# A change to a kernel

A Trainium2 kernel in raw Bass. Each change is traced through the code before it is run; then its result is given, and at the end why.

## The inputs

From the reference program:

~~~python
D_MODEL = 1024
BATCH = 1
SEQ = 256
DEPTH = 2
GRID_W = 64
CTX_LEN = 256
D_CONV = 512
CONV_K = 31
D_SSD = 512
SSD_HEADDIM = 64
SSD_HEADS = D_SSD // SSD_HEADDIM
SSD_GROUPS = 2
SSD_STATE = 128
SSD_CONV_K = 5
SSD_CHUNK = 128
D_BC = SSD_GROUPS * SSD_STATE
D_XBC = D_SSD + 2 * D_BC
D_MIX = D_CONV + D_SSD
D_IN = 2 * D_CONV + D_SSD + D_XBC + 2 * SSD_HEADS
MOE_GROUPS = 4
MOE_PER_GROUP = 4
N_EXPERTS = MOE_GROUPS * MOE_PER_GROUP
MOE_TOPK = 2
EXPERT_FF = 256
RMS_EPS = 1e-6
LN_EPS = 1e-5
DEPTH_2 = 4
CHUNK = 64
N_MIXERS = 3
EPS = 1e-6
N_FOX = (DEPTH_2 + 2) // 3
N_S5 = (DEPTH_2 + 1) // 3
N_POOL = DEPTH_2 // 3
FOX_HEADS = 16
FOX_HEAD_DIM = D_MODEL // FOX_HEADS
Q_BLOCK = 128
FOX_IN = 3 * D_MODEL + FOX_HEADS
FORGET_BIAS_CENTER = 3.0
S5_GROUP = 16
S5_GROUPS = D_MODEL // S5_GROUP
S5_STATE = 64
S5_DT_MIN = 1e-3
S5_DT_MAX = 1e-1
POOL_WINDOWS = (2, 4, 8, 16)
POOL_GROUPS = len(POOL_WINDOWS)
POOL_WIDTH = D_MODEL // POOL_GROUPS
F32 = jnp.float32
def setup_inputs(seed=0):
    out = dict(first_inputs(seed))
    for name, value in second_inputs(seed + 1).items():
        if name != "x":
            out[name + "_2"] = value
    return out
def setup_inputs(seed=0):
    import zlib
    import numpy as np
    out = dict(_drawn_inputs(seed))
    spreads = {}
    factors = {'g_mix': 3.019,
     'conv_ln_g': 5.606,
     'conv_ln_b': 5.427,
     'ssd_conv_b': 7.797,
     'd_skip': 64.0,
     'ssd_norm_g': 8.363,
     'b_router_group': 39.857,
     'b_router_expert': 27.828,
     's5_a_re_2': 64.0,
     's5_b_re_2': 2.92,
     's5_b_im_2': 2.849,
     's5_c_re_2': 2.9,
     's5_c_im_2': 2.858,
     'pool_b_2': 8.0,
     'g_ffn': 4.906,
     'conv_b': 2.727}
    for name, (base, spread) in spreads.items():
        noise = np.random.default_rng([zlib.crc32(name.encode()), seed]).standard_normal(out[name].shape)
        drawn = base * np.exp(spread * noise) if base else spread * noise
        out[name] = jnp.asarray(drawn.astype(out[name].dtype))
    for name, factor in factors.items():
        out[name] = (out[name] * factor).astype(out[name].dtype)
    return out
~~~

## The kernel

This version passes the check below. Parts that the changes do not touch are left out, as marked.

~~~python
import math
from contextlib import ExitStack
import numpy as np
import concourse.bass as bass
import concourse.mybir as mybir
ALU = mybir.AluOpType
ACT = mybir.ActivationFunctionType
AX = mybir.AxisListType
F32 = mybir.dt.float32
BF16 = mybir.dt.bfloat16
F32R = mybir.dt.float32r
I32 = mybir.dt.int32
P = 128
D = 1024
KC = D // P
T = 256
TB = T // P
GRID_W = 64
ROWS = T // GRID_W
DEPTH = 2
TAPS = 31
HALF = TAPS // 2
STAPS = 5
HEADS = 8
HD = 64
EXPERTS = 16
# ... lines 27 to 32 stand in the diff
S5_LEVELS = 8
BATCH = 4
POOLS = 4
RING = 4
HIGH = 2
TCOLS = 2 * P
TILE = KC * TCOLS
# ... lines 40 to 59 left out
for _n, _s in VEC_SHAPES:
    VEC_AT[_n] = (_at, _s)
# ... lines 62 to 68 stand in the diff
    CON_AT[_n] = (_at, _s)
    _at += int(np.prod(_s))
NCON = _at
def const_arrays():
    i = np.arange(P)
    up = (i[:, None] <= i[None, :]).astype(np.float32)
    lo = (i[:, None] >= i[None, :]).astype(np.float32)
    one = np.ones((P, P), np.float32)
    c = {
        "ident": np.eye(P, dtype=np.float32),
# ... lines 79 to 84 stand in the diff
    }
    con = np.concatenate([c[n].reshape(P, -1) for n, _ in CONSTS], 1).astype(np.float32)
# ... lines 87 to 89 left out
    return con, masks.astype(mybir.dt.np(BF16)), np.ascontiguousarray(pool)
ADA_TILES = 6 * D // TCOLS
# ... lines 92 to 98 stand in the diff
        plan += [(("win", l), WIN_TILES, WIN_TILES * l)]
# ... lines 100 to 106 stand in the diff
        elif i == 1:
            plan += [(("s5in", i), HALF_D, 0), (("glu", i), 2 * HALF_D, 0)]
# ... lines 109 to 113 left out
TILE_AT, SPLIT_AT, DOWN_AT = {}, {}, {}
SPLIT, SHARED, DOWNS = [], [], 0
_at = 0
for _n, _k, _ in PLAN:
    TILE_AT[_n], SPLIT_AT[_n] = _at, len(SPLIT)
    for _i in range(_k):
# ... lines 120 to 126 stand in the diff
def shared(c):
    return SHARED[c] > (SHARED[c - 1] if c else 0)
def program(nc, dram, out, known):
    ctx = ExitStack()
    seen, count, sems = {}, {}, {}
    def sem(name):
        if name not in sems:
            sems[name] = ctx.enter_context(nc.semaphore(name))
            count[name] = 0
        return sems[name]
    def done(name, key=None, by=1):
        s = sem(name)
        count[name] += by
        seen[name, key] = count[name]
        return s, by
    def at(name, key=None):
        return sem(name), known.get((name, key), 1)
    def loop_base(name, key, total):
        sem(name)
        seen[name, key] = count[name]
        count[name] += total
        return seen[name, key]
    def base(name, key):
        sem(name)
        return known.get((name, key), 0)
    with ctx:
        def sb(name, shape, dt=F32):
            return ctx.enter_context(nc.sbuf_tensor(name, [P] + list(shape), dt))
# ... lines 155 to 159 left out
        high = [sb(f"high{i}", [TILE]) for i in range(HIGH)]
        dring, dring_r = zip(*(shared_sb(f"dring{i}", [D]) for i in range(RING)))
        dhigh = [sb(f"dhigh{i}", [D]) for i in range(HIGH)]
# ... lines 163 to 166 left out
        HT, HT_r = shared_sb("HT", [KC, 2 * T])
        MIX, MIX_r = shared_sb("MIX", [KC, 2 * T])
        wide = sb("wide", [4160])
        border, border_r = shared_sb("border", [3176])
        zs_b = sb("zs_b", [4 * 2 * T])
        ssdb, ssdb_r = shared_sb("ssdb", [KC * 2 * T])
        sig = sb("sig", [2, 2 * T])
# ... lines 174 to 180 left out
        aneg = sb("aneg", [2, 16])
        nacum = sb("nacum", [TB, 16])
# ... lines 183 to 189 stand in the diff
            o, s = VEC_AT[name]
            x = vec[:, o:o + int(np.prod(s))]
            return x if len(s) == 1 else x.rearrange("p (a b) -> p a b", a=s[0])
        def k(name):
            o, s = CON_AT[name]
            return con[:, o:o + int(np.prod(s))]
        identb, mask_f, mask_b, zeros = msk[:, 0:P], msk[:, P:2 * P], msk[:, 2 * P:3 * P], msk[:, 3 * P:]
        ident = k("ident")
        def view(buf, off, *shape):
            x = buf[:, off:off + int(np.prod(shape))]
            names = "abcd"[:len(shape)]
            if len(shape) == 1:
                return x
            return x.rearrange(f"p ({' '.join(names)}) -> p {' '.join(names)}",
                               **dict(zip(names[:-1], shape[:-1])))
# ... lines 205 to 211 left out
        dec_f0, dec_f1 = view(wide, 0, 2, T), view(wide, 512, 2, P)
        dec_b1, dec_b0 = view(wide, 768, 2, T), view(wide, 1280, 2, P)
# ... lines 214 to 220 stand in the diff
        xtok, btok = view(ssdb, 0, TB, 512), view(ssdb, 1024, TB, 2, P)
# ... lines 222 to 246 left out
        counts = view(border, 0, POOLS, T)
# ... lines 248 to 253 stand in the diff
            nc.tensor.wait_ge(sem("low_pool"), c + 1 + RING * g)
            return r(high[c % HIGH][:]), r(ring_r[SPLIT[c] % RING][:])
        def make_low(eng, engine, c, g=0):
            if engine == "dve" and not shared(c):
                return
            cut = TILE // 2 if shared(c) else 0
            at_ = slice(0, cut) if engine == "dve" else slice(cut, TILE)
            w, h = ring[SPLIT[c] % RING][:, at_], high[c % HIGH][:, at_]
            eng.wait_ge(sem("high"), c + 1 + RING * g)
            low = r(ring_r[SPLIT[c] % RING][:, at_])
            eng.tensor_tensor(low, w, h, ALU.subtract).then_inc(sem(f"low_{engine}"), 1)
        def make_down_low(eng, engine, d, g=0):
            at_ = slice(0, D // 2) if engine == "dve" else slice(D // 2, D)
            w, h = dring[d % RING][:, at_], dhigh[d % HIGH][:, at_]
            eng.wait_ge(sem("down_high"), d + 1 + RING * g)
            low = r(dring_r[d % RING][:, at_])
            eng.tensor_tensor(low, w, h, ALU.subtract).then_inc(sem(f"down_low_{engine}"), 1)
        def slices_loop(eng, slices, one, apart=0):
# ... lines 272 to 274 left out
            with eng.Fori(apart, turns) as g:
                for j in range(RING):
# ... lines 277 to 282 stand in the diff
                if t >= RING:
                    sp.wait_ge(sem("tile_free"), t - RING + 1 + RING * g)
                sp.dma_start(ring[t % RING][:], src).then_inc(sem(f"tile_loaded{t % RING}"), 16)
            def load_down(d, src, g=0):
# ... lines 287 to 293 stand in the diff
                    d0 = DOWN_AT[name]
# ... lines 295 to 315 left out
        def _(pool):
# ... lines 317 to 322 left out
            def swiglu(name, slices):
                c0, d0 = SPLIT_AT[name], DOWN_AT[name]
                def one(j, g):
                    if c0 + j + 2 < len(SPLIT):
                        make_low(pool, "pool", c0 + j + 2, g)
                    if j + 1 < slices:
# ... lines 329 to 334 stand in the diff
                for n in range(S5_LEVELS):
# ... lines 336 to 348 left out
            def clear_wide(key, after):
                pool.wait_ge(*after)
                nc.gpsimd.memset(wide[:], 0.0).then_inc(*done("wide_zero", key))
            nc.gpsimd.memset(border[:], 0.0).then_inc(*done("border_zero", 0))
            make_low(pool, "pool", 0)
            make_low(pool, "pool", 1)
# ... lines 355 to 362 stand in the diff
            tiles(("foxin", 0))
# ... lines 364 to 370 left out
            tiles(("foxout", 0))
            swiglu(("ffn", 0), FFN_SLICES)
            pool.wait_ge(*at("x_ready", (("ffn", 0), KC - 1)))
            pool.dma_start(bblk, dram["s5_b"]).then_inc(*done("s5_loaded", 0, 16))
            pool.dma_start(cT, dram["s5_c"]).then_inc(*done("s5_loaded", 1, 16))
            tiles(("s5in", 1))
# ... lines 377 to 380 left out
            tiles(("glu", 1))
# ... lines 382 to 386 left out
            tiles(("foxin", 3))
            tiles(("foxout", 3))
            swiglu(("ffn", 3), FFN_SLICES)
        mm = nc.tensor.matmul
        @block.tensor
        def _(pe):
            def mm3(o, a, b, first, last, **kw):
                mm(o, a[0], b[0], start=first, stop=last and bool(kw), **kw)
                mm(o, a[0], b[1], start=False, stop=last and bool(kw), **kw)
                return mm(o, a[1], b[0], start=False, stop=last, **kw)
# ... lines 397 to 412 left out
                    i.then_inc(sem("tile_free"), 1)
# ... lines 414 to 539 left out
            def wout(l, tok):
                groups = [(lambda bank: bank[:, 0:tok.stop], by_column(HT_r, MIX_r, tok, j % 2)) for j in range(KC)]
                project(("wout", l), groups, [0, 1, 2, 3], lambda c: at("mixed", (l, c)),
                        lambda j: at("res_dve", (("wout", l), j)))
            def router(l, blocks):
# ... lines 545 to 564 stand in the diff
                for c in range(KC):
                    pe.wait_ge(*ready(c))
                def gate_up(j, g):
                    wh, wl = low_ready(c0 + j, g)
                    for m in range(2):
                        for c in range(KC):
                            a = slice(c * TCOLS + m * P, c * TCOLS + m * P + P)
                            i = mm3(ps[4 + j % 2][:, m * T:m * T + T], (wh[:, a], wl[:, a]), (r(xh(c)), r(xl(c))),
                                    c == 0, c == KC - 1)
                    i.then_inc(sem("tile_free"), 1)
                def down(j, g):
                    d = d0 + j
                    pe.wait_ge(sem("down_low_dve"), d + 1 + RING * g)
                    pe.wait_ge(sem("down_low_pool"), d + 1 + RING * g)
                    pe.wait_ge(sem("hidden"), hid0 + j + 1 + RING * g)
                    dh, dl = r(dhigh[d % HIGH][:]), r(dring_r[d % RING][:])
# ... lines 581 to 584 left out
                    i.then_inc(sem("down_free"), 1)
# ... lines 586 to 716 left out
                nc.tensor.sem_inc(sem("tile_free"), 1)
# ... lines 718 to 720 left out
            pe.wait_ge(sem("vec_loaded"), 16 * 2)
            for l in range(DEPTH):
                both, last = slice(0, 2 * T), l == DEPTH - 1
# ... lines 724 to 736 left out
                mean4(("ssd_ms", l), lambda c: sq[:, 4 + c, tok], 6, tok, lambda c: at("ssd_sq", l))
# ... lines 738 to 747 stand in the diff
                mean_square(name, slice(0, T))
# ... lines 749 to 758 left out
        act_fn = nc.scalar.activation
        @block.scalar
        def _(act):
# ... lines 762 to 769 left out
            def make_high(c, g=0):
                if c >= len(SPLIT):
                    return
                t = SPLIT[c]
                act.wait_ge(sem(f"tile_loaded{t % RING}"), 16 * (t // RING + 1) + 16 * g)
                if c >= HIGH:
                    act.wait_ge(sem("tile_free"), SPLIT[c - HIGH] + 1 + RING * g)
                nc.scalar.copy(r(high[c % HIGH][:]), ring[t % RING][:]).then_inc(sem("high"), 1)
            def make_down_high(d, g=0):
                act.wait_ge(sem(f"down_loaded{d % RING}"), 16 * (d // RING + 1) + 16 * g)
                if d >= HIGH or not isinstance(g, int):
                    act.wait_ge(sem("down_free"), d - HIGH + 1 + RING * g)
                nc.scalar.copy(r(dhigh[d % HIGH][:]), dring[d % RING][:]).then_inc(sem("down_high"), 1)
            def ada(l):
                for j in range(ADA_TILES):
                    act.wait_ge(sem("tile_free"), TILE_AT["ada", l] + j + 1)
# ... lines 786 to 789 left out
                        act.wait_ge(sem("vec_loaded"), 32)
# ... lines 791 to 881 left out
            def mixer_norms(l, tok):
# ... lines 883 to 887 left out
                act_fn(rms[:, tok], ps[7][:, tok], ACT.Sqrt, bias=k("eps5")).then_inc(*done("ln_root", l))
                act.wait_ge(*at("mean4", ("ssd_ms", l)))
                act.wait_ge(*at("ln_rstd", l))
                act_fn(rms[:, tok], ps[6][:, tok], ACT.Sqrt, bias=k("eps6")).then_inc(*done("ssd_root", l))
# ... lines 892 to 896 left out
                for c in range(KC):
                    if c >= 4:
                        act.wait_ge(*at("ssd_out", (l, c - 4)))
                    nc.scalar.copy(r(HT_r[:, c, tok]), MIX[:, c, tok]).then_inc(*done("mix_high", (l, c)))
            def router(l):
# ... lines 902 to 912 stand in the diff
                def one(j, g):
                    act.wait_ge(sem("tile_free"), t0 + j + 1 + RING * g)
                    act_fn(gact[:, j % 2, :], ps[4 + j % 2][:, 0:T], ACT.Silu).then_inc(sem("gate_act"), 1)
                    make_high(c0 + j + 2, g)
                    if j + 1 < slices:
                        make_down_high(d0 + j + 1, g)
# ... lines 919 to 923 left out
            def fox(i_layer):
                for j in range(24):
                    act.wait_ge(*proj_at(("foxin", i_layer), j))
                    bank = ps[j % 4]
# ... lines 928 to 934 left out
                    tiles_after(("foxin", i_layer), j)
# ... lines 936 to 961 left out
                    tiles_after(("s5in", 1), j)
# ... lines 963 to 976 left out
                    tiles_after(("glu", 1), 2 * j + 1)
# ... lines 978 to 980 left out
            act.wait_ge(sem("x_loaded"), 16)
            act.wait_ge(sem("con_loaded"), 16)
            act.wait_ge(sem("vec_loaded"), 32)
            for l in range(DEPTH):
# ... lines 985 to 988 left out
                squares(("mix", l), slice(0, 2 * T),
                        (lambda c: at("x_ready", (("moe", l - 1, 1), c))) if l else lambda c: (sem("x_loaded"), 16))
# ... lines 991 to 1001 left out
                for a in range(HALF_D):
                    tiles_after(("wout", l), 2 * a + 1)
# ... lines 1004 to 1012 stand in the diff
                squares(name, slice(0, T), lambda c: at("x_ready", (("ffn", i_layer - 1), c) if i_layer else ("first", c)))
# ... lines 1014 to 1026 left out
        stt, tt, ts = nc.vector.scalar_tensor_tensor, nc.vector.tensor_tensor, nc.vector.tensor_scalar
        tss = nc.vector.tensor_single_scalar
        @block.vector
        def _(dve):
            dve.wait_ge(sem("con_loaded"), 16)
            dve.wait_ge(sem("vec_loaded"), 32)
            dve.wait_ge(sem("x_loaded"), 16)
# ... lines 1034 to 1244 left out
            def router(l, n):
# ... lines 1246 to 1266 left out
                tt(rt[:, 1, 0:n, 4:8], a(2), mx.to_broadcast([P, n, 4]), ALU.subtract).then_inc(*done("rt_shift", l))
                first_max(a(4), a(5), a(2), mx, n)
                stt(a(6), a(4), -BIG, a(2), ALU.mult, ALU.add)
                dve.drain()
# ... lines 1271 to 1276 stand in the diff
                tt(a(10), rt[:, 2, 0:n, 4:8], a(7), ALU.mult)
# ... lines 1278 to 1282 left out
                dve.drain()
# ... lines 1284 to 1307 stand in the diff
                    if c0 + j + 2 < len(SPLIT):
# ... lines 1309 to 1311 left out
                    dve.drain()
# ... lines 1313 to 1323 stand in the diff
            def fox(i_layer):
                j_fox = i_layer // 3
                tiles(("foxin", i_layer))
# ... lines 1327 to 1407 left out
                tiles(("s5in", 1))
# ... lines 1409 to 1457 left out
                    tiles(("glu", 1), j)
# ... lines 1459 to 1491 left out
            for l in range(DEPTH):
# ... lines 1493 to 1509 left out
                dve.drain()
# ... lines 1511 to 1518 stand in the diff
            dve.drain()
            for c in range(KC):
                stt(XT2[:, c, :], XT2[:, c, :], v("g_final")[:, c:c + 1], rstd[:, 0:T], ALU.mult, ALU.mult)\
                    .then_inc(*done("x_ready", ("first", c)))
            dve.drain()
            for i_layer in range(4):
# ... lines 1525 to 1530 left out
                else:
# ... lines 1532 to 1538 stand in the diff
    return seen
def win_taken(l, j):
    ch = W_IN_ORDER[j]
    return ("gated", (l, ch)) if ch < 4 else ("win_act", (l, j))
def lay_out(a):
# ... lines 1544 to 1552 left out
    def slices(w, n):
        return [cols(w[:, TCOLS * i:TCOLS * i + TCOLS]) for i in range(n)]
    def gate_up(g, u, j):
        return cols(np.concatenate([g[:, P * j:P * j + P], u[:, P * j:P * j + P]], 1))
# ... lines 1557 to 1622 left out
    dram = {n: nc.dram_tensor(f"in_{n}", x.shape, mybir.dt.from_np(x.dtype), kind="ExternalInput").ap()
            for n, x in arrays.items()}
# ... lines 1625 to 1636 left out
~~~

## The check

Each version is built for the chip and then run in the instruction-level simulator with its race detector on. The run must end, and the outputs must be finite and agree with the reference within bounds. A version can fail by a data race, a semaphore race, a deadlock, NaN or inf, wrong values, a read of memory that it has not written, or a refusal by the build. The simulator fills memory that was never written with NaN and refuses most reads of bytes that still belong to an earlier tile.

## Change 1, to the kernel above

~~~diff
--- before.py
+++ after.py
@@ -27,6 +27,9 @@
 FF = P
 EXPERT_FF = 256
 SLICES = EXPERTS * EXPERT_FF // FF
+PER_BLOCK = EXPERT_FF // FF
+OVER = 8
+OVER_SLICES = OVER * PER_BLOCK
 FFN_SLICES = 2816 // FF
 FOX_HEADS = 16
 S5_CH = 32
@@ -62,7 +65,8 @@
     _at += int(np.prod(_s))
 NVEC = _at
 CONSTS = ([("ident", (P,)), ("fw4", (4, P)), ("bw4", (4, P)), ("mean1024", (P,)), ("mean512", (P,)),
-           ("first4", (4,)), ("eps6", (1,)), ("eps5", (1,)), ("halfpi", (1,))])
+           ("first4", (4,)), ("first_row", (EXPERTS,)), ("over_row", (EXPERTS,)), ("expert_id", (EXPERTS,)),
+           ("block_id", (OVER,)), ("eps6", (1,)), ("eps5", (1,)), ("halfpi", (1,))])
 CON_AT = {}
 _at = 0
 for _n, _s in CONSTS:
@@ -79,6 +83,10 @@
         "fw4": np.concatenate([up, up, one, one], 1),
         "bw4": np.concatenate([one, one, lo, lo], 1),
         "mean1024": one / D, "mean512": one / (D // 2),
+        "first_row": np.broadcast_to(np.arange(EXPERTS, dtype=np.float32) * P - 1, (P, EXPERTS)),
+        "over_row": np.broadcast_to((EXPERTS - 1 - np.arange(EXPERTS, dtype=np.float32)) * P, (P, EXPERTS)),
+        "expert_id": np.broadcast_to(np.arange(EXPERTS, dtype=np.float32), (P, EXPERTS)),
+        "block_id": np.broadcast_to(np.arange(OVER, dtype=np.float32), (P, OVER)),
         "first4": np.broadcast_to(np.arange(4, 0, -1, dtype=np.float32), (P, 4)),
         "eps6": np.full((P, 1), 1e-6, np.float32), "eps5": np.full((P, 1), 1e-5, np.float32),
         "halfpi": np.full((P, 1), math.pi / 2, np.float32),
@@ -92,7 +100,7 @@
 WIN_TILES = len(W_IN_ORDER) // 2
 HALF_D = D // TCOLS
 RAW = ("ada", "poolw")
-WITH_DVE = ("moe", "ffn", "foxin", "foxout", "s5in", "glu")
+WITH_DVE = ("moe", "over", "ffn", "foxin", "foxout", "s5in", "glu")
 def tile_plan():
     plan = [(("ada", 0), ADA_TILES, 0)]
     for l in range(DEPTH):
@@ -100,7 +108,7 @@
         if l + 1 < DEPTH:
             plan += [(("ada", l + 1), ADA_TILES, ADA_TILES * (l + 1))]
         plan += [(("wout", l), HALF_D, HALF_D * l)]
-        plan += [(("moe", l, s), SLICES, SLICES * l) for s in (range(2) if l == 0 else range(1))]
+        plan += [(("moe", l), SLICES, SLICES * l), (("over", l), OVER_SLICES, SLICES * l)]
     for i in range(4):
         if i in (0, 3):
             plan += [(("foxin", i), 3 * HALF_D, 3 * HALF_D * (i // 3)), (("foxout", i), HALF_D, HALF_D * (i // 3))]
@@ -120,7 +128,7 @@
         if _n[0] not in RAW:
             SPLIT.append(_at + _i)
             SHARED.append((SHARED[-1] if SHARED else 0) + (_n[0] in WITH_DVE))
-    if _n[0] in ("moe", "ffn"):
+    if _n[0] in ("moe", "over", "ffn"):
         DOWN_AT[_n] = DOWNS
         DOWNS += _k
     _at += _k
@@ -183,7 +191,6 @@
         wst = sb("wst", [2, TB, 16])
         rt = sb("rt", [4, 4, 20])
         rs1 = sb("rs1", [16, 4, 4])
-        comb = sb("comb", [4, 16])
         s5p = sb("s5p", [20, S5_CH])
         ps = [ctx.enter_context(nc.psum_tensor(f"bank{b}", [P, 512], F32)) for b in range(8)]
         def v(name):
@@ -214,7 +221,20 @@
         off_f, off_b = view(wide, 1536, 2, T), view(wide, 2048, 2, T)
         mix0, mix1 = view(wide, 2560, 2, T), view(wide, 3072, 2, T)
         part0, part1 = view(wide, 3584, 2, P), view(wide, 3840, 2, P)
-        cw = view(wide, 0, EXPERTS, T)
+        htok, ytok = view(wide, 0, 2 * TB, D), view(wide, 0, 2, 2, D)
+        xrows, yrows = view(zs_b, 0, 2, D), view(ssdb, 0, 2, D)
+        xT = HT_r[:].rearrange("p a b -> p (a b)").rearrange("p (q h c t) -> p q h c t", q=2, h=2, c=KC)
+        hrows = view(border, 1536, 2, P)
+        sigf = sig[:].rearrange("p a b -> p (a b)")
+        pick, picked, row = view(sigf, 0, 2, 4, EXPERTS), view(sigf, 128, 4, EXPERTS), view(sigf, 192, 4, EXPERTS)
+        past, extra, prod = view(sigf, 256, 4, EXPERTS), view(sigf, 320, 4, EXPERTS), view(sigf, 384, 2, 4, EXPERTS)
+        slot_f, weight = view(sigf, 512, 2, 4), view(sigf, 520, 2, 4)
+        in_block, below = view(sigf, 528, OVER, EXPERTS), view(sigf, 656, OVER, EXPERTS)
+        over_f = view(sigf, 784, OVER)
+        slot, over_expert = view(sigf, 792, 2, 4).bitcast(I32), view(sigf, 800, OVER).bitcast(I32)
+        overflow = view(sigf, 808, 1).bitcast(I32)
+        x_slots = nc.dram_tensor("x_slots", ((EXPERTS + OVER) * P, D), F32, kind="Internal").ap()
+        y_slots = nc.dram_tensor("y_slots", ((EXPERTS + OVER) * P, D), F32, kind="Internal").ap()
         hid = view(border_r, 0, 2, 2, T)
         gact = view(border, 1024, 2, T)
         hraw = view(border, 1536, T)
@@ -248,6 +268,8 @@
         def proj_at(name, j):
             return at("proj", (name, j)) if j % 2 == 0 else (sem("tile_free"), TILE_AT[name] + j // 2 + 1)
         block = ctx.enter_context(nc.Block())
+        def sum_at(c, stream=0):
+            return ps[c // 2 if stream == 0 else 7 - c // 2], (c % 2) * T
         def low_ready(c, g=0):
             if shared(c):
                 nc.tensor.wait_ge(sem("low_dve"), SHARED[c] + RING * g)
@@ -277,6 +299,15 @@
                     one(j, g)
             for j in range(turns * RING, slices):
                 one(j, 0)
+        def rows_loaded(name, b):
+            return sem(f"x_loaded{b % 2}_{name[0]}{name[1]}")
+        def if_overflow(eng, l, run, else_):
+            eng.wait_ge(*at("overflow", l))
+            blocks_ = eng.value_load(overflow[0:1, 0:1], min_val=0, max_val=OVER)
+            with eng.If(blocks_ > 0):
+                run()
+            with eng.Else():
+                else_()
         @block.sync
         def _(sp):
             def load(t, src, g=0):
@@ -287,7 +318,33 @@
                 if d >= RING:
                     sp.wait_ge(sem("down_free"), d - RING + 1 + RING * g)
                 sp.dma_start(dring[d % RING][:], src).then_inc(sem(f"down_loaded{d % RING}"), 16)
+            def over(name, first):
+                t0, d0, l = TILE_AT[name], DOWN_AT[name], name[1]
+                def run():
+                    for b in range(OVER):
+                        e = sp.value_load(over_expert[0:1, b:b + 1], min_val=0, max_val=EXPERTS - 1)
+                        for i in range(PER_BLOCK):
+                            j = PER_BLOCK * b + i
+                            load(t0 + j, dram["moe"][bass.ds(first + i + PER_BLOCK * e, 1)].rearrange("a p c -> p (a c)"))
+                            load_down(d0 + j, dram["moe_down"][bass.ds(first + i + PER_BLOCK * e, 1)].rearrange("a p c -> p (a c)"))
+                def skip():
+                    for i in range(RING):
+                        sp.wait_ge(sem(f"tile_loaded{i}"), 16 * ((t0 - i + RING - 1) // RING))
+                        sp.sem_inc(sem(f"tile_loaded{i}"), 16 * OVER_SLICES // RING)
+                        sp.wait_ge(sem(f"down_loaded{i}"), 16 * ((d0 - i + RING - 1) // RING))
+                        sp.sem_inc(sem(f"down_loaded{i}"), 16 * OVER_SLICES // RING)
+                if_overflow(sp, l, run, skip)
             for name, n, first in PLAN:
+                if name[0] == "over":
+                    over(name, first)
+                    continue
+                if name == ("wout", 0):
+                    sp.wait_ge(sem("vec_loaded"), 32)
+                    none = zeros.bitcast(F32).unsqueeze(1).to_broadcast([P, 4, D // 4])
+                    for slots_, b0 in ((x_slots, 0), (y_slots, EXPERTS)):
+                        rows = slots_.rearrange("(b p) (q c) -> p b q c", p=P, q=4)
+                        for b in range(b0, EXPERTS + OVER):
+                            sp.dma_start(rows[:, b], none).then_inc(sem("slots_cleared"), 16)
                 t0, src = TILE_AT[name], dram[name[0]]
                 if name in DOWN_AT:
                     downs = dram[name[0] + "_down"]
@@ -329,6 +386,57 @@
                         make_down_low(pool, "pool", d0 + j + 1, g)
                 make_down_low(pool, "pool", d0)
                 slices_loop(pool, slices, one)
+            def scatter(l, blocks):
+                pool.wait_ge(sem("slots_cleared"), 16 * (EXPERTS + 2 * OVER))
+                pool.wait_ge(*at("slots", l))
+                for b in range(blocks):
+                    pool.wait_ge(*at("h_tok", (l, b)))
+                    for i in range(2):
+                        pool.indirect_dma_start(x_slots, bass.IndirectOffsetOnAxis(slot[:, i, b:b + 1], 0), htok[:, b, :], None)\
+                            .then_inc(*done("x_scattered", (l, b, i), 16))
+                pool.wait_ge(*at("x_scattered", (l, blocks - 1, 1)))
+            def experts(name, blocks, row0):
+                c0, d0, slices, turned0 = SPLIT_AT[name], DOWN_AT[name], PER_BLOCK * blocks, base("x_turned", name)
+                def rows(b, g):
+                    src = x_slots[bass.ds(row0 + P * b + 2 * P * g, P)] if not isinstance(g, int) else \
+                        x_slots[row0 + P * b:row0 + P * b + P]
+                    pool.dma_start(xrows[:, b % 2, :], src).then_inc(rows_loaded(name, b), 16)
+                def one(j, g):
+                    if j + 2 < slices:
+                        make_low(pool, "pool", c0 + j + 2, g)
+                    if j + 1 < slices:
+                        make_down_low(pool, "pool", d0 + j + 1, g)
+                    if j % 2 == 0 and j // 2 + 2 < blocks:
+                        pool.wait_ge(sem("x_turned"), turned0 + j // 2 + 1 + RING // 2 * g)
+                        rows(j // 2 + 2, g)
+                if turned0:
+                    pool.wait_ge(sem("x_turned"), turned0)
+                for b in range(2):
+                    rows(b, 0)
+                if name[0] == "over":
+                    for a in range(2):
+                        make_low(pool, "pool", c0 + a)
+                make_down_low(pool, "pool", d0)
+                slices_loop(pool, slices, one)
+            def moe(l, blocks):
+                scatter(l, blocks)
+                experts(("moe", l), EXPERTS, 0)
+                name = ("over", l)
+                def skip():
+                    pool.drain()
+                    pool.sem_inc(sem("low_pool"), OVER_SLICES)
+                    pool.sem_inc(sem("down_low_pool"), OVER_SLICES)
+                if_overflow(pool, l, lambda: experts(name, OVER, EXPERTS * P), skip)
+                for a in range(2):
+                    make_low(pool, "pool", SPLIT_AT[name] + OVER_SLICES + a)
+                for p in range(2):
+                    pool.wait_ge(sem(f"y_stored{p}"), base(f"y_stored{p}", name) + 16 * OVER // 2)
+                for b in range(blocks):
+                    if b >= 2:
+                        pool.wait_ge(*at("y_turned", (l, b - 2)))
+                    for i in range(2):
+                        pool.indirect_dma_start(ytok[:, b % 2, i, :], None, y_slots, bass.IndirectOffsetOnAxis(slot[:, i, b:b + 1], 0))\
+                            .then_inc(*done(f"y_tok{b % 2}", (l, b, i), 16))
             def rotations(b, batch):
                 tab = table[b]
                 ptt = nc.gpsimd.tensor_tensor
@@ -355,8 +463,7 @@
             for l in range(DEPTH):
                 tiles(("win", l), lambda: clear_wide(l, at("mean_square", ("mix", l))))
                 tiles(("wout", l))
-                for s in range(2 if l == 0 else 1):
-                    swiglu(("moe", l, s), SLICES)
+                moe(l, 2 * TB if l == 0 else TB)
                 if l == 0:
                     pool.wait_ge(*at("x_ready", (("moe", 0, 1), KC - 1)))
                     nc.gpsimd.memset(border[:], 0.0).then_inc(*done("border_zero", 1))
@@ -545,20 +652,96 @@
                 for c in range(KC):
                     pe.wait_ge(*at("normed", (("ffn", l), c)))
                 small_rows(6, 0, 20, v(f"w_rt{l}"), MIX_r, HT_r, blocks).then_inc(*done("logits", l))
-            def comb_rows(l, s):
-                pe.wait_ge(*at("comb", l))
-                for j in range(EXPERTS // 2):
-                    if j >= 2:
-                        pe.wait_ge(*at("cw_sb", (l, s, j - 2)))
-                    for e in range(2):
-                        for b in range(TB):
-                            at_e = comb[:, 2 * s + b, 2 * j + e:2 * j + e + 1]
-                            i = mm(ps[6 + j % 2][:, e * T + b * P:e * T + b * P + P],
-                                   at_e.to_broadcast([P, P]), ident, start=True, stop=True)
-                    i.then_inc(*done("cw", (l, s, j)))
+            def tokens(l, blocks):
+                for b in range(blocks):
+                    if b >= 2:
+                        pe.wait_ge(*at("h_tok", (l, b - 2)))
+                    t = slice(b * P, b * P + P)
+                    for c in range(KC):
+                        o = ps[2 * (b % 2) + c // 4][:, (c % 4) * P:(c % 4) * P + P]
+                        mm(o, MIX_r[:, c, t], ident, start=True, stop=False)
+                        i = mm(o, HT_r[:, c, t], ident, start=False, stop=True)
+                    i.then_inc(*done("h_turned", (l, b)))
+                fw = k("fw4")
+                up, one = fw[:, 0:P], fw[:, 2 * P:3 * P]
+                pe.wait_ge(*at("picks", l))
+                for b in range(blocks):
+                    o = ps[6][:, 128 + EXPERTS * b:128 + EXPERTS * b + EXPERTS]
+                    for b2 in range(b + 1):
+                        mm(o, up if b2 == b else one, picked[:, b2, :], start=b2 == 0, stop=b2 == b)
+                for b in range(blocks):
+                    i = mm(ps[6][:, 256:256 + EXPERTS], one, picked[:, b, :], start=b == 0, stop=b == blocks - 1)
+                i.then_inc(*done("ranks", l))
+            def experts(name, blocks):
+                c0, d0, slices = SPLIT_AT[name], DOWN_AT[name], PER_BLOCK * blocks
+                split0, raw0, hid0, taken0 = (base(x, name) for x in ("x_split", "hid_raw", "hidden", "out_taken"))
+                loop_base("x_turned", name, blocks)
+                loop_base("hid_turned", name, slices)
+                def turn_rows(b, g):
+                    pe.wait_ge(rows_loaded(name, b), 16 * (b // 2 + 1) + 16 * g)
+                    if split0 or b or not isinstance(g, int):
+                        pe.wait_ge(sem("x_split"), split0 + b + RING // 2 * g)
+                    for c in range(KC):
+                        i = nc.tensor.transpose(ps[6 + c // 4][:, (c % 4) * P:(c % 4) * P + P],
+                                                xrows[:, b % 2, c * P:c * P + P], ident)
+                    i.then_inc(sem("x_turned"), 1)
+                def gate_up(j, g, half):
+                    b = j // 2
+                    wh, wl = low_ready(c0 + j, g)
+                    pe.wait_ge(sem("x_split"), split0 + b + 1 + RING // 2 * g)
+                    for c in range(half * KC // 2, (half + 1) * KC // 2):
+                        a = slice(c * TCOLS, c * TCOLS + TCOLS)
+                        i = mm3(ps[4 + j % 2][:, 0:TCOLS], (r(xT[:, b % 2, 0, c, :]), r(xT[:, b % 2, 1, c, :])),
+                                (wh[:, a], wl[:, a]), c == 0, c == KC - 1)
+                    if half:
+                        i.then_inc(sem("tile_free"), 1)
+                def turn_hidden(j, g):
+                    pe.wait_ge(sem("hid_raw"), raw0 + j + 1 + RING * g)
+                    nc.tensor.transpose(ps[4 + j % 2][:, TCOLS:TCOLS + P], hrows[:, j % 2, :], ident).then_inc(sem("hid_turned"), 1)
+                def down(j, g):
+                    d, b = d0 + j, j // 2
+                    if j % 2 == 0 and (taken0 or b >= 2 or not isinstance(g, int)):
+                        pe.wait_ge(sem("out_taken"), taken0 + b - 1 + RING // 2 * g)
+                    pe.wait_ge(sem("down_low_dve"), d + 1 + RING * g)
+                    pe.wait_ge(sem("down_low_pool"), d + 1 + RING * g)
+                    pe.wait_ge(sem("hidden"), hid0 + j + 1 + RING * g)
+                    dh, dl = r(dhigh[d % HIGH][:]), r(dring_r[d % RING][:])
+                    h = (r(hid[:, j % 2, 0, 0:P]), r(hid[:, j % 2, 1, 0:P]))
+                    for n in range(2):
+                        a = slice(n * D // 2, (n + 1) * D // 2)
+                        i = mm3(ps[2 * (b % 2) + n][:], h, (dh[:, a], dl[:, a]), j % 2 == 0, j % 2 == 1)
+                    i.then_inc(sem("down_free"), 1)
+                def one(j, g):
+                    if j % 2 == 0 and j // 2 + 1 < blocks:
+                        turn_rows(j // 2 + 1, g)
+                    if j + 1 < slices:
+                        gate_up(j + 1, g, 0)
+                    turn_hidden(j, g)
+                    if j + 1 < slices:
+                        gate_up(j + 1, g, 1)
+                    down(j, g)
+                turn_rows(0, 0)
+                gate_up(0, 0, 0)
+                gate_up(0, 0, 1)
+                slices_loop(pe, slices, one, 0 if taken0 else 1)
+            def moe(l, blocks):
+                tokens(l, blocks)
+                experts(("moe", l), EXPERTS)
+                def skip():
+                    pe.drain()
+                    for name, n in (("tile_free", OVER_SLICES), ("down_free", OVER_SLICES), ("x_turned", OVER),
+                                    ("hid_turned", OVER_SLICES)):
+                        pe.sem_inc(sem(name), n)
+                if_overflow(pe, l, lambda: experts(("over", l), OVER), skip)
+                pe.wait_ge(sem("out_taken"), base("out_taken", ("over", l)) + OVER)
+                for b in range(blocks):
+                    pe.wait_ge(*at("y_sum", (l, b)))
+                    for c in range(KC):
+                        bank, col = sum_at(c, b // TB)
+                        i = nc.tensor.transpose(bank[:, col + (b % TB) * P:col + (b % TB) * P + P],
+                                                ytok[:, b % 2, 0, c * P:c * P + P], ident)
+                    i.then_inc(*done("y_turned", (l, b)))
             def swiglu(name, slices, xh, xl, ready):
-                if name == ("moe", 0, 1):
-                    pe.wait_ge(*at("x_ready", (("moe", 0, 0), KC - 1)))
                 c0, d0, hid0 = SPLIT_AT[name], DOWN_AT[name], base("hidden", name)
                 for b in range(4):
                     mm(ps[b][:], zeros[:, 0:P], zeros, start=True, stop=True)
@@ -738,10 +921,7 @@
                 wout(l, tok)
                 mean_square(("ffn", l), tok)
                 router(l, 2 if last else 4)
-                for s in range(1 if last else 2):
-                    comb_rows(l, s)
-                    swiglu(("moe", l, s), SLICES, lambda c, s=s: MIX_r[:, c, s * T:s * T + T],
-                           lambda c, s=s: HT_r[:, c, s * T:s * T + T], lambda c: at("cw_sb", (l, s, EXPERTS // 2 - 1)))
+                moe(l, TB if last else 2 * TB)
             mean_square(("final1",), slice(0, T))
             for i_layer in range(4):
                 name = (("fox", 0), ("s5",), ("pool",), ("fox", 3))[i_layer]
@@ -902,11 +1082,68 @@
                 act.wait_ge(*at("rt_shift", l))
                 act_fn(rt[:, 2, :, 0:4], rt[:, 1, :, 0:4], ACT.Exp)
                 act_fn(rt[:, 2, :, 4:8], rt[:, 1, :, 4:8], ACT.Exp).then_inc(*done("rt_exp", l))
-            def comb_rows(l, s):
-                for j in range(EXPERTS // 2):
-                    act.wait_ge(*at("cw", (l, s, j)))
-                    nc.scalar.copy(cw[:, 2 * j:2 * j + 2, :].rearrange("p a b -> p (a b)"), ps[6 + j % 2][:])\
-                        .then_inc(*done("cw_sb", (l, s, j)))
+            def experts(name, blocks, row0):
+                t0, c0, d0, slices = TILE_AT[name], SPLIT_AT[name], DOWN_AT[name], PER_BLOCK * blocks
+                turned0, hid_turned0 = base("x_turned", name), base("hid_turned", name)
+                taken0 = loop_base("out_taken", name, blocks)
+                stored0 = [loop_base(f"y_stored{p}", name, 16 * blocks // 2) for p in range(2)]
+                loop_base("gate_act", name, slices)
+                loop_base("x_high", name, blocks)
+                loop_base("hid_high", name, slices)
+                def split_rows(b, g):
+                    act.wait_ge(sem("x_turned"), turned0 + b + 1 + RING // 2 * g)
+                    for n in range(2):
+                        i = nc.scalar.copy(r(xT[:, b % 2, 0, 4 * n:4 * n + 4, :].rearrange("p a b -> p (a b)")), ps[6 + n][:])
+                    i.then_inc(sem("x_high"), 1)
+                def store(b, g):
+                    act.wait_ge(sem("down_free"), d0 + 2 * b + 2 + RING * g)
+                    if stored0[b % 2] or b >= 2 or not isinstance(g, int):
+                        act.wait_ge(sem(f"y_stored{b % 2}"), stored0[b % 2] + 16 * (b // 2) + 16 * g)
+                    for n in range(2):
+                        i = nc.scalar.copy(yrows[:, b % 2, n * D // 2:(n + 1) * D // 2], ps[2 * (b % 2) + n][:])
+                    i.then_inc(sem("out_taken"), 1)
+                    act.wait_ge(sem("out_taken"), taken0 + b + 1 + RING // 2 * g)
+                    dst = y_slots[row0 + P * b:row0 + P * b + P] if isinstance(g, int) else \
+                        y_slots[bass.ds(row0 + P * b + 2 * P * g, P)]
+                    act.dma_start(dst, yrows[:, b % 2, :]).then_inc(sem(f"y_stored{b % 2}"), 16)
+                def one(j, g):
+                    act.wait_ge(sem("tile_free"), t0 + j + 1 + RING * g)
+                    act_fn(gact[:, j % 2, 0:P], ps[4 + j % 2][:, 0:P], ACT.Silu).then_inc(sem("gate_act"), 1)
+                    if j + 2 < slices:
+                        make_high(c0 + j + 2, g)
+                    act.wait_ge(sem("hid_turned"), hid_turned0 + j + 1 + RING * g)
+                    nc.scalar.copy(r(hid[:, j % 2, 0, 0:P]), ps[4 + j % 2][:, TCOLS:TCOLS + P]).then_inc(sem("hid_high"), 1)
+                    if j % 2 == 0 and j // 2 + 1 < blocks:
+                        split_rows(j // 2 + 1, g)
+                    if j + 1 < slices:
+                        make_down_high(d0 + j + 1, g)
+                    if j % 2:
+                        store(j // 2, g)
+                if name[0] == "over":
+                    for a in range(2):
+                        make_high(c0 + a)
+                make_down_high(d0)
+                split_rows(0, 0)
+                slices_loop(act, slices, one, 0 if taken0 else 1)
+            def moe(l, blocks):
+                for b in range(blocks):
+                    act.wait_ge(*at("h_turned", (l, b)))
+                    for n in range(2):
+                        i = nc.scalar.copy(htok[:, b, n * D // 2:(n + 1) * D // 2], ps[2 * (b % 2) + n][:])
+                    i.then_inc(*done("h_tok", (l, b)))
+                experts(("moe", l), EXPERTS, 0)
+                name = ("over", l)
+                def skip():
+                    act.drain()
+                    for n, by in (("high", OVER_SLICES), ("down_high", OVER_SLICES), ("gate_act", OVER_SLICES),
+                                  ("hid_high", OVER_SLICES), ("x_high", OVER), ("out_taken", OVER)):
+                        act.sem_inc(sem(n), by)
+                    for p in range(2):
+                        act.wait_ge(sem(f"y_stored{p}"), base(f"y_stored{p}", name))
+                        act.sem_inc(sem(f"y_stored{p}"), 16 * OVER // 2)
+                if_overflow(act, l, lambda: experts(name, OVER, EXPERTS * P), skip)
+                for a in range(2):
+                    make_high(SPLIT_AT[name] + OVER_SLICES + a)
             def swiglu(name, slices):
                 t0, c0, d0 = TILE_AT[name], SPLIT_AT[name], DOWN_AT[name]
                 loop_base("gate_act", name, slices)
@@ -1004,9 +1241,7 @@
                 squares(("ffn", l), tok, lambda c: at("res_dve", (("wout", l), c)))
                 split_high(("ffn", l), MIX_r, HT, bias(1), 1 if last else 2)
                 router(l)
-                for s in range(1 if last else 2):
-                    comb_rows(l, s)
-                    swiglu(("moe", l, s), SLICES)
+                moe(l, TB if last else 2 * TB)
             squares(("final1",), slice(0, T), lambda c: at("x_ready", (("moe", 1, 0), c)))
             for i_layer in range(4):
                 name = (("fox", 0), ("s5",), ("pool",), ("fox", 3))[i_layer]
@@ -1271,6 +1506,11 @@
                 nc.vector.tensor_reduce(m2, a(6), AX.X, ALU.max)
                 dve.drain()
                 first_max(a(7), a(8), a(6), m2, n)
+                for g in range(4):
+                    for i, hot in enumerate((a(4), a(7))):
+                        tt(pick[:, i, 0:n, 4 * g:4 * g + 4], hot, a(0)[:, :, g:g + 1].to_broadcast([P, n, 4]), ALU.mult)
+                dve.drain()
+                tt(picked[:, 0:n, :], pick[:, 0, 0:n, :], pick[:, 1, 0:n, :], ALU.add).then_inc(*done("picks", l))
                 dve.wait_ge(*at("rt_exp", l))
                 nc.vector.tensor_reduce(gs, rt[:, 2, 0:n, 0:4], AX.X, ALU.add)
                 tt(a(9), rt[:, 2, 0:n, 4:8], a(4), ALU.mult)
@@ -1284,24 +1524,105 @@
                 tt(wsum, wsum, gs, ALU.mult)
                 dve.drain()
                 nc.vector.reciprocal(wsum, wsum)
-                tt(a(9), a(9), a(10), ALU.add)
-                dve.drain()
-                tt(a(9), a(9), wsum.to_broadcast([P, n, 4]), ALU.mult)
-                dve.drain()
-                for g in range(4):
-                    i = tt(comb[:, 0:n, 4 * g:4 * g + 4], a(9), a(0)[:, :, g:g + 1].to_broadcast([P, n, 4]), ALU.mult)
-                i.then_inc(*done("comb", l))
-            def swiglu(name, slices, weighted):
+                dve.drain()
+                for i, w in enumerate((w1, w2)):
+                    tt(weight[:, i, 0:n].unsqueeze(2), w, wsum, ALU.mult)
+                dve.wait_ge(*at("ranks", l))
+                rank = ps[6][:, 128:128 + EXPERTS * n].rearrange("p (a b) -> p a b", a=n)
+                total = ps[6][:, 256:256 + EXPERTS]
+                blocks_, upto, before, shift = (extra[:, i, :] for i in range(4))
+                tss(past[:, 0:n, :], rank, P + 0.5, ALU.is_gt)
+                tss(blocks_, total, P + 0.5, ALU.is_gt)
+                for m in (2, 3):
+                    dve.drain()
+                    stt(blocks_, total, m * P + 0.5, blocks_, ALU.is_gt, ALU.add)
+                dve.drain()
+                nc.vector.tensor_tensor_scan(upto, k("fw4")[:, 2 * P:2 * P + EXPERTS], blocks_, 0.0, ALU.mult, ALU.add)
+                dve.drain()
+                tt(before, upto, blocks_, ALU.subtract)
+                dve.drain()
+                stt(shift, before, float(P), k("over_row"), ALU.mult, ALU.add)
+                dve.drain()
+                per = lambda x: x.unsqueeze(1).to_broadcast([P, n, EXPERTS])
+                tt(row[:, 0:n, :], past[:, 0:n, :], per(shift), ALU.mult)
+                dve.drain()
+                tt(row[:, 0:n, :], row[:, 0:n, :], rank, ALU.add)
+                dve.drain()
+                tt(row[:, 0:n, :], row[:, 0:n, :], per(k("first_row")), ALU.add)
+                dve.drain()
+                for i in range(2):
+                    tt(prod[:, i, 0:n, :], pick[:, i, 0:n, :], row[:, 0:n, :], ALU.mult)
+                dve.drain()
+                nc.vector.tensor_reduce(slot_f[:, :, 0:n], prod[:, :, 0:n, :], AX.X, ALU.add)
+                dve.drain()
+                nc.vector.tensor_copy(slot[:, :, 0:n], slot_f[:, :, 0:n]).then_inc(*done("slots", l))
+                ids, by_e = k("block_id").unsqueeze(2).to_broadcast([P, OVER, EXPERTS]), \
+                    lambda x: x.unsqueeze(1).to_broadcast([P, OVER, EXPERTS])
+                tt(in_block, ids, by_e(before), ALU.is_ge)
+                tt(below, ids, by_e(upto), ALU.is_lt)
+                dve.drain()
+                tt(in_block, in_block, below, ALU.mult)
+                dve.drain()
+                tt(in_block, in_block, by_e(k("expert_id")), ALU.mult)
+                dve.drain()
+                nc.vector.tensor_reduce(over_f, in_block, AX.X, ALU.add)
+                dve.drain()
+                nc.vector.tensor_copy(over_expert, over_f)
+                nc.vector.tensor_copy(overflow, upto[:, EXPERTS - 1:EXPERTS])
+                dve.drain().then_inc(*done("overflow", l))
+            def experts(name, blocks):
+                c0, d0, slices = SPLIT_AT[name], DOWN_AT[name], PER_BLOCK * blocks
+                act0, high0, hid_high0 = (base(x, name) for x in ("gate_act", "x_high", "hid_high"))
+                for n, total in (("x_split", blocks), ("hid_raw", slices), ("hidden", slices)):
+                    loop_base(n, name, total)
+                def split_rows(b, g):
+                    dve.wait_ge(sem("x_high"), high0 + b + 1 + RING // 2 * g)
+                    for n in range(2):
+                        hi, lo = (xT[:, b % 2, i, 4 * n:4 * n + 4, :].rearrange("p a b -> p (a b)") for i in range(2))
+                        i = tt(r(lo), ps[6 + n][:], hi, ALU.subtract)
+                    i.then_inc(sem("x_split"), 1)
+                def one(j, g):
+                    dve.wait_ge(sem("gate_act"), act0 + j + 1 + RING * g)
+                    tt(hrows[:, j % 2, :], gact[:, j % 2, 0:P], ps[4 + j % 2][:, P:TCOLS], ALU.mult).then_inc(sem("hid_raw"), 1)
+                    if j + 2 < slices:
+                        make_low(dve, "dve", c0 + j + 2, g)
+                    dve.wait_ge(sem("hid_high"), hid_high0 + j + 1 + RING * g)
+                    tt(r(hid[:, j % 2, 1, 0:P]), ps[4 + j % 2][:, TCOLS:TCOLS + P], hid[:, j % 2, 0, 0:P], ALU.subtract)\
+                        .then_inc(sem("hidden"), 1)
+                    if j % 2 == 0 and j // 2 + 1 < blocks:
+                        split_rows(j // 2 + 1, g)
+                    if j + 1 < slices:
+                        make_down_low(dve, "dve", d0 + j + 1, g)
+                if name[0] == "over":
+                    for a in range(2):
+                        make_low(dve, "dve", c0 + a)
+                make_down_low(dve, "dve", d0)
+                split_rows(0, 0)
+                slices_loop(dve, slices, one)
+            def moe(l, blocks):
+                experts(("moe", l), EXPERTS)
+                name = ("over", l)
+                def skip():
+                    dve.drain()
+                    for n, by in (("low_dve", OVER_SLICES), ("down_low_dve", OVER_SLICES), ("x_split", OVER),
+                                  ("hid_raw", OVER_SLICES), ("hidden", OVER_SLICES)):
+                        dve.sem_inc(sem(n), by)
+                if_overflow(dve, l, lambda: experts(name, OVER), skip)
+                for a in range(2):
+                    make_low(dve, "dve", SPLIT_AT[name] + OVER_SLICES + a)
+                for b in range(blocks):
+                    dve.wait_ge(*at(f"y_tok{b % 2}", (l, b, 1)))
+                    y1, y2 = ytok[:, b % 2, 0, :], ytok[:, b % 2, 1, :]
+                    tss(y1, y1, weight[:, 0, b:b + 1], ALU.mult)
+                    dve.drain()
+                    stt(y1, y2, weight[:, 1, b:b + 1], y1, ALU.mult, ALU.add).then_inc(*done("y_sum", (l, b)))
+            def swiglu(name, slices):
                 c0, d0, act0 = SPLIT_AT[name], DOWN_AT[name], base("gate_act", name)
                 loop_base("hidden", name, slices)
                 def one(j, g):
                     dve.wait_ge(sem("gate_act"), act0 + j + 1 + RING * g)
                     tt(hraw, gact[:, j % 2, :], ps[4 + j % 2][:, T:2 * T], ALU.mult)
                     dve.drain()
-                    if weighted:
-                        e = j // 2 + RING // 2 * g
-                        tt(hraw, hraw, cw[:, e, :], ALU.mult)
-                        dve.drain()
                     nc.vector.tensor_copy(r(hid[:, j % 2, 0, :]), hraw)
                     dve.drain()
                     tt(r(hid[:, j % 2, 1, :]), hraw, hid[:, j % 2, 0, :], ALU.subtract).then_inc(sem("hidden"), 1)
@@ -1313,11 +1634,14 @@
                 make_down_low(dve, "dve", d0)
                 slices_loop(dve, slices, one)
             def add_sum(name, gates=None, stream=0):
-                slices = SLICES if gates is not None else FFN_SLICES
-                dve.wait_ge(sem("down_free"), DOWN_AT[name] + slices)
+                if gates is None:
+                    dve.wait_ge(sem("down_free"), DOWN_AT[name] + FFN_SLICES)
+                else:
+                    dve.wait_ge(*at("y_turned", (name[1], TB * stream + TB - 1)))
                 for c in range(KC):
                     x = XT[:, c, stream * T:stream * T + T]
-                    p = ps[c // 2][:, (c % 2) * T:(c % 2) * T + T]
+                    bank, col = sum_at(c, stream)
+                    p = bank[:, col:col + T]
                     i = tt(x, p, x, ALU.add) if gates is None else stt(x, p, gates(c), x, ALU.mult, ALU.add)
                     i.then_inc(*done("x_ready", (name, c)))
                 dve.drain()
@@ -1511,8 +1835,8 @@
                 router(l, 2 * streams)
                 if l == 0:
                     s5_powers()
+                moe(l, TB * streams)
                 for s in range(streams):
-                    swiglu(("moe", l, s), SLICES, True)
                     add_sum(("moe", l, s), lambda c: mod[l][:, 40 + c, s:s + 1], s)
             dve.wait_ge(*at("root", ("final1",)))
             nc.vector.reciprocal(rstd[:, 0:T], rms[:, 0:T])
@@ -1532,7 +1856,7 @@
                     pooling()
                 dve.drain()
                 scale(("ffn2", i_layer), 1, lambda c, s: v(f"ffn_g{i_layer}")[:, c:c + 1], None, H2h)
-                swiglu(("ffn", i_layer), FFN_SLICES, False)
+                swiglu(("ffn", i_layer), FFN_SLICES)
                 add_sum(("ffn", i_layer))
             scale(("final2",), 1, lambda c, s: v("fin_g")[:, c:c + 1])
             dve.drain().then_inc(*done("x_ready", "end"))
~~~

### Trace

1. Hunks in order.
- Constants: PER_BLOCK=2, OVER=8, OVER_SLICES=16; con gains 16+16+16+8 columns.
- Plan: ("moe", l) runs once per layer (32 slices), then ("over", l) (16). "over" joins WITH_DVE and DOWN_AT.
- Buffers: comb and cw go. htok and ytok lie in wide, xrows in zs_b, yrows in ssdb, xT in HT_r, hrows in border, and routing scratch in sig. DRAM gains x_slots and y_slots.
- Helpers: sum_at, rows_loaded, if_overflow.
- sync: over() with run/skip, and 32 clearing DMAs before ("wout", 0).
- gpsimd: scatter, row loads, gather.
- tensor: tokens, ranks (bank 6), row transposes (6, 7), gate_up and hidden (4, 5), down (0-3), final transposes.
- scalar and vector: splits, stores, slot arithmetic, weighted sum. add_sum waits on y_turned.

2. Extents. htok and ytok are each 4·1024 = 4096 of wide's 4160. xrows fill 2048 of zs_b's 4·2·256 = 2048. yrows take 2048 of ssdb's 4096. xT is 2·2·8·128 = 4096 = HT_r's 8·512. hrows end at 1792 of border's 3176. sig holds 1024 and the last word used is 808. con grows 224 bytes and comb frees 256. All fit.

3. Slot arithmetic. `up` holds k<=m, so ranks are inclusive, 1 upward, and earlier token blocks add `one`. Rank 1 of expert e gives 128e−1+1 = 128e. Rank 129 gives 128e−1+129+128·before+128(15−e) = 128(16+before). That is the first overflow row. Can eight overflow blocks be exceeded? Layer 0 has 512 tokens and 1024 picks. The cheapest overflow blocks cost 385 picks for three, so eight need over 1026 picks; the maximum is seven. The scan multiplies state by ones (fw4 columns 256..271) and adds blocks_, giving an inclusive prefix. over_f selects ids in [before, upto), else expert 0. Slots are distinct, which matters because the Trainium skill's DMA page warns about repeated scatter indices.

4. Vector hazards in the router. pick reads a(7) straight after first_max; is it drained? The earlier line `stt(a(6), a(4), ...)` likewise follows first_max directly, but first_max's body is left out, so that drain is not printed. The later chain drains between dependents. `total` and `rank` are each the only PSUM input of their instruction. Bank 6 is later overwritten by turn_rows(0), with no x_split wait in layer 0. That turn waits for rows_loaded, behind scatter, behind `done("slots", l)`, which follows every vector read of rank and total. Closed.

5. DRAM initialisation. x_slots is cleared for blocks 0..23 and y_slots for 16..23: 24+8 = 32 DMAs. The scatter waits 16·(16+16) = 512, the full total. y_slots blocks 0..15 are each stored before the gather. All scatters share a counter, but the wait is for the last cumulative value, so partial completions cannot meet it. `none` is 512 bf16 seen as 256 fp32, repeated four times: 1024 columns. Layer 1 leaves finite stale x rows in unused slots, which no token gathers.

6. Token transposes. Blocks 0 and 2 use banks 0,1, and blocks 1 and 3 use 2,3; b=2 waits h_tok of 0. Each 128-column group runs start=True, then start=False, before the next group starts, so clearing the bank's bits loses no open sum. down(0) reuses bank 0 only after rows are loaded, hence after all h_tok. HT_r becomes xT after x_turned, which follows the token matmuls on TensorE; matmuls complete in program order per the Trainium skill's TensorE page.

7. Expert loop, first trips. Pool issues rows 0 and 1. turn_rows(0) gives x_turned=1, scalar x_high=1, vector x_split=1; then gate_up(0) writes bank 4. In one(0): turn_rows(1) waits x_split 1, gate_up(1) begins in bank 5, and turn_hidden(0) waits hid_raw 1, so scalar and vector have finished reading bank 4's gate and up. Scalar copies the high half, and vector subtracts after hid_high. down(0) waits hidden 1. gate_up(2) reuses bank 4 after down(0). No two engines meet in 4 or 5.
Banks 6 and 7: scalar then vector, then the next turn waits x_split. xT[b%2] is rewritten after x_turned b+1, issued after gate_up of block b−2.

8. Can that loop stall? Scalar's store at j=1 waits down_free for slice 1. TensorE's down(1) follows gate_up(2), whose high and low for c0+2 were made in one(0), and whose x_split 2 was made in one(0). Down lows for slice 1 also come from one(0). Pool at j=2 asks for x_turned 2, signalled in TensorE's one(0). No cycle.

9. Middle trip, g=3, j=0: slice 12, block 6. down waits out_taken ≥ 0−1+6 = 5, so block 4, the last user of banks 0,1, is copied. The row wait is 16+48 = 64 on parity 0, the fourth load. The store waits y_stored0 ≥ 48, blocks 0,2,4. In turn g Pool loads blocks 2g+2 and 2g+3. The turn-count lines are left out; the old guard `j + 1 < slices` already needs the last slice outside the loop. With seven looped turns of four, slices 28..31 are static and the last looped row load is block 15. The tail then runs with g=0.

10. Overflow run and skip. Run: base turned0=16 in layer 0, Pool waits it before reloading xrows, and down waits taken0−1 = 15, covering block 14 in banks 0,1. Skip: every counter that run raises must be raised equally. sync adds 64 to each of four tile_loaded and down_loaded counters, after waiting that all prior loads landed. scalar adds high, down_high, gate_act, hid_high 16, x_high and out_taken 8, and y_stored 64 each after its waits. vector adds low_dve, down_low_dve, hid_raw, hidden 16 and x_split 8. Pool adds two lots of 16, and TensorE tile_free, down_free, hid_turned 16 and x_turned 8. Name by name this matches experts. Could an early increment satisfy an older wait? Each compute engine drains first and raises only counters it otherwise raises itself. Closed. The row-load counters carry the layer's and phase's name, so skip owes none.

11. Hand-over to the next tiles. In-loop guards `j + 2 < slices` stop at the phase's end; over's run makes its own first two, and afterwards scalar, Pool and vector prepare SPLIT_AT+16 and +17. For win tiles vector returns and Pool covers the full tile. Every slice has exactly one high and one low.

12. Gather and sum. Pool waits both y_stored totals; for b≥2 it waits y_turned b−2 before reusing ytok. htok's scatter had completed on the same counter Pool waited. Vector waits the second gather of its block, drains between the multiply and the fused add, and y_sum releases TensorE. Stream 0 lands in banks 0-3 and stream 1 in 7-4. add_sum for stream 0 therefore reads banks that TensorE no longer writes. TensorE waits out_taken base+8 first.

13. Remaining places. All xT and hid writes carry r(), the form the old hidden writes had. `x_ready` keys (moe, l, s) survive in add_sum, as its waiters need. s5_powers sits between router and moe, and its buffers are left out. The sequencers' reads of overflow follow a drain carrying the increment.

14. Weighing. No fault was followed to an end. The riskiest new access is turn_rows(0) overwriting bank 6 beside vector's rank reads; it closes at `pool.wait_ge(*at("slots", l))`. Residual risk lies in the omitted loop count, first_max and s5_powers. The forecast is a pass.

Verdict before the run: it passes the check (chance of passing: 77 in 100).

### Result

The version passed the check.

## Why change 1 passed

A near version failed with a semaphore race:

~~~text
SemaphoreRace: DVE (I-16813) waits for semaphore $132 y_tok >= 32, which can be met by Pool (I-1780) (incremented it to 16), Pool (I-1783) (incremented it to 32) and also by Pool (I-1786) (incremented it to 48), Pool (I-1789) (incremented it to 64): on hardware the wait may pass after either.
~~~

From that version to this one:

~~~diff
--- before.py
+++ after.py
@@ -437,5 +437,5 @@
                     for i in range(2):
                         pool.indirect_dma_start(ytok[:, b % 2, i, :], None, y_slots, bass.IndirectOffsetOnAxis(slot[:, i, b:b + 1], 0))\
-                            .then_inc(*done("y_tok", (l, b, i), 16))
+                            .then_inc(*done(f"y_tok{b % 2}", (l, b, i), 16))
             def rotations(b, batch):
                 tab = table[b]
@@ -1612,5 +1612,5 @@
                     make_low(dve, "dve", SPLIT_AT[name] + OVER_SLICES + a)
                 for b in range(blocks):
-                    dve.wait_ge(*at("y_tok", (l, b, 1)))
+                    dve.wait_ge(*at(f"y_tok{b % 2}", (l, b, 1)))
                     y1, y2 = ytok[:, b % 2, 0, :], ytok[:, b % 2, 1, :]
                     tss(y1, y1, weight[:, 0, b:b + 1], ALU.mult)
~~~

The easiest place to break was the count for the token gathers. Pool issues blocks 0 and 1 without a wait between them, since only `if b >= 2:` brings `pool.wait_ge(*at("y_turned", (l, b - 2)))`. Four gathers of 16 can then be in flight together.

In the near version all four raised one `y_tok`. The message says that Vector's wait for 32 could be met by the increments to 16 and 32, and also by those to 48 and 64. These are likely blocks 0 and 1 of a layer's gather. The Trainium skill's DMA page states the rule: completions of a later DMA can fill the count of an earlier one, so each in-flight slot needs its own semaphore.

Here `done(f"y_tok{b % 2}", (l, b, i), 16)` and the matching `at` give each `ytok` half its own counter. Block 0's pair brings `y_tok0` to 32. Block 2 raises it next, but only after `y_turned` of block 0, which needs `y_sum`, which Vector issues after its wait. Within a pair, the wait asks for the full 32. Layer 1's gathers come after `at("slots", l)`, which Vector signals after all its layer 0 waits.

On a chip. No chip run of this version is shown, and a pass in the simulator leaves that open.

The trace in hindsight. Step 12 came nearest: it named the `y_turned` wait before `ytok` is reused. It did not say that blocks 0 and 1 are in flight together, nor that the counter is split by `b % 2`. Step 14 ranked bank 6 as the riskiest place instead.

Step 9 is false in "64 on parity 0". At g=3, j=0 TensorE calls `turn_rows(1, g)`, for block 7, so 16+48 = 64 is waited on parity 1. Block 6's rows were awaited at j=2 of g=2, 32+32 = 64 on parity 0.

Steps 4, 9 and 13 left doubts on `first_max`, the turn count and `s5_powers`; the pass settles them for the simulator. Whether the run took the overflow branch is not shown.

To carry over. When gathers into alternating buffers are in flight together and a wait counts only some of them, check that each buffer has its own completion semaphore, and that its next raise is ordered after the consumer's wait on the previous one, or after the increments that this wait counts.
